# A change to a kernel

A Trainium2 kernel in raw Bass. Each change is traced through the code before it is run; then its result is given, and at the end why.

## The inputs

From the reference program:

~~~python
D_MODEL = 1024
BATCH = 1
SEQ = 256
DEPTH = 2
N_MIXERS = 2
N_META = 16
GRID_W = 64
NA_KH = 8
NA_KW = 16
NA_HEADS = 16
NA_HEAD_DIM = D_MODEL // NA_HEADS
DA_HEADS = 8
DA_HEAD_DIM = D_MODEL // (2 * DA_HEADS)
T5_BUCKETS = 32
T5_MAX_DIST = 128
Q_BLOCK = 128
D_FF = int(math.ceil(8 * D_MODEL / 3 / 128)) * 128
FFN_RES = 0.5
RMS_EPS = 1e-6
N_A_LAYERS = (DEPTH + 1) // 2
N_B_LAYERS = DEPTH // 2
DEPTH_2 = 1
CHUNK = 64
RW_HEADS = 8
RW_HEAD_DIM = 64
RW_WIDTH = RW_HEADS * RW_HEAD_DIM
RW_DECAY_LORA = 64
RW_AAA_LORA = 64
RW_GATE_LORA = 128
RW_GN_EPS = 64e-5
ML_HEADS = 4
ML_HEAD_DIM = 128
ML_WIDTH = ML_HEADS * ML_HEAD_DIM
ML_CONV = 4
ML_NORM_EPS = 1e-5
N_BRANCH = 2
PEER_HEADS = 8
PEER_KEYS = 128
PEER_EXPERTS = PEER_KEYS * PEER_KEYS
PEER_QDIM = 256
PEER_HALF = PEER_QDIM // 2
PEER_TOPK = 16
PEER_TOKEN_BLOCK = 128
RW_COLS = 3 * RW_WIDTH + RW_DECAY_LORA + RW_AAA_LORA + RW_GATE_LORA
ML_COLS = 4 * ML_WIDTH + 2 * ML_HEADS
GATE_COLS = N_BRANCH * D_MODEL
def setup_inputs(seed=0):
    out = dict(first_inputs(seed))
    for name, value in second_inputs(seed + 1).items():
        if name != "x":
            out[name + "_2"] = value
    return out
def setup_inputs(seed=0):
    import zlib
    import numpy as np
    out = dict(_drawn_inputs(seed))
    spreads = {}
    factors = {'da_subln_g': 4.03,
     'norm1_g_2': 6.213,
     'rw_a0_2': 6.694,
     'rw_k_k_2': 36.72,
     'rw_k_a_2': 5.085,
     'rw_gn_w_2': 64.0,
     'rw_gn_b_2': 64.0,
     'ml_conv_q_b_2': 200.0,
     'ml_conv_k_b_2': 200.0,
     'ml_b_i_2': 64.0,
     'ml_norm_w_2': 64.0,
     'gate_b_2': 8.0,
     'norm2_g_2': 50.24,
     'final_g_2': 21.571,
     'rw_w0_2': 4.647,
     'rw_w_up_2': 8.0,
     'ml_conv_q_w_2': 8.0,
     'ml_conv_k_w_2': 8.0,
     'ml_b_f_2': 21.501,
     'peer_w_q_2': 3.575,
     'peer_sub_keys_2': 3.46,
     'peer_u_2': 4.238,
     'peer_v_2': 3.545}
    for name, (base, spread) in spreads.items():
        noise = np.random.default_rng([zlib.crc32(name.encode()), seed]).standard_normal(out[name].shape)
        drawn = base * np.exp(spread * noise) if base else spread * noise
        out[name] = __import__('jax').numpy.asarray(drawn.astype(out[name].dtype))
    for name, factor in factors.items():
        out[name] = (out[name] * factor).astype(out[name].dtype)
    return out
~~~

## The kernel

This version passes the check below. Parts that the changes do not touch are left out, as marked.

~~~python
import math
from contextlib import ExitStack
import numpy as np
import concourse.bass as bass
from concourse import mybir
F32 = mybir.dt.float32
F32R = mybir.dt.float32r
U32 = mybir.dt.uint32
ALU = mybir.AluOpType
ACT = mybir.ActivationFunctionType
AX = mybir.AxisListType
P = 128
D = 1024
KD = D // P
SEQ = 256
META = 16
T = SEQ + META
DEPTH = 2
F = 2816
KF = F // P
# ... lines 21 to 25 left out
CH = 64
# ... lines 27 to 32 left out
Z_TILES = 46
# ... lines 34 to 37 left out
PH = 8
TOPK = 16
NKEY = 128
EARLY = 40
# ... lines 42 to 51 left out
SLOTS = 4
SLOT_COLS = 11 * P
# ... lines 54 to 62 left out
ROWS_A = {"b_v": (0, 1024), "lambda": (1024, 256)}
N_ROWS_A = 1280
class Tally:
    def __init__(self, sem):
        self.sem = sem
# ... lines 68 to 83 left out
        self.marks = marks
    def used(self, slot, turn):
        return turn * (SLOTS * self.marks // self.n) + -(-(slot + 1) * self.marks // self.n)
def plan_ring(stream):
    last, fills, first = [None] * SLOTS, [0] * SLOTS, 0
    for w in stream:
        w.first = first
        w.held = list(last)
        w.fills_before = list(fills)
        for i in range(w.n):
            last[i % SLOTS] = first + i
            fills[i % SLOTS] += 1
        first += w.n
def back(slot, turn, n):
    return (slot - n, turn) if slot >= n else (slot - n + SLOTS, turn - 1)
def outputs_of(w, kt, slot, turn):
    per_item = w.cols // P
    tiles = range(slot * per_item, (slot + 1) * per_item)
# ... lines 102 to 117 left out
def program(nc, a, out, dump=None):
    dump = dump or {}
    with ExitStack() as whole:
        def sb_in(ctx, name, shape, dt=F32):
            return ctx.enter_context(nc.sbuf_tensor(name, shape, dt))
        def tally(name):
            return Tally(whole.enter_context(nc.semaphore(name)))
        ps = whole.enter_context(nc.psum_tensor("ps", [P, 8, 512], F32))
# ... lines 126 to 128 left out
        ident = sb_in(whole, "ident", [P, P])
        ones = sb_in(whole, "ones", [P, P])
# ... lines 131 to 133 left out
        loaded = tally("loaded")
        stored = tally("stored")
        v_step, a_step, p_step = tally("v_step"), tally("a_step"), tally("p_step")
# ... lines 137 to 143 stand in the diff
        W = {name: Weights(a[name], n) for name, n in marks.items()}
        order = []
        for i in range(DEPTH):
            kind = ("na", "da")[i % 2]
# ... lines 148 to 154 left out
        def load_head(sp, w):
            for i in range(min(SLOTS, w.n)):
                if w.held[i] is not None:
                    sp.wait_ge(lo_done.sem, w.held[i] + 1)
# ... lines 159 to 179 left out
        def pe_linear(pe, w, parts, rhs, kt, ntok, nbuf, bank0=0):
            per_item, nparts = w.cols // P, parts[0].shape[1]
            for i, slot, turn in grouped(pe, w.n, SLOTS):
                pe.wait_ge(lo_done.sem, i + (w.first + 1))
                for t in range(per_item):
                    within, k = divmod(slot * per_item + t, kt)
                    m = turn * (SLOTS * per_item // kt) + within
                    bank = bank0 + within % nbuf
# ... lines 188 to 204 left out
KEY_TILES = [(0, 96), (96, 80), (176, 96)]
# ... lines 206 to 209 left out
TERMS = ((0, 0), (0, 1), (1, 0))
META_BATCHES = [(0, 12), (12, 4)]
def first_block(nc, a, env):
    whole, sb_in, ps, h2, cols, W, col, ident, ones = (
        env[x] for x in ("whole", "sb_in", "ps", "h", "cols", "W", "col", "ident", "ones"))
    ring, ring_full, hi_done, lo_done, loaded = (env[x] for x in ("ring", "ring_full", "hi_done", "lo_done", "loaded"))
    V, A = nc.vector, nc.scalar
    def flags(*names):
        own.extend(nc.alloc_semaphore(name="f_" + n) for n in names)
        return own[-len(names):]
    own = []
    stages = []
# ... lines 222 to 240 stand in the diff
    bias_in = flags("bias_in_0", "bias_in_1", "bias_in_2")
    meta_in, meta_zero, m_scored, m_shifted, m_exped, m_normed, m_turned, m_kept, m_pv, m_hi, m_lo = flags(
        "meta_in", "meta_zero", "m_scored", "m_shifted", "m_exped", "m_normed", "m_turned", "m_kept", "m_pv", "m_hi", "m_lo")
    h_in = flags("h_in_0", "h_in_1", "h_in_2", "h_in_3")
    small_in, ones_in, rows_in, v_link, lam_in, lam_out = flags("small_in", "ones_in", "rows_in", "v_link", "lam_in", "lam_out")
    o_taken, sub_squared, sub_std, sub_scaled, o_turned, late_v, warm_in = flags("o_taken", "sub_squared", "sub_std", "sub_scaled", "o_turned", "late_v", "warm_in")
    with ExitStack() as ctx:
# ... lines 248 to 250 left out
        parts = [sb_in(ctx, "w_hi", [P, SLOTS, SLOT_COLS], F32R)]
# ... lines 252 to 257 left out
        sq = sb_in(ctx, "sq", [P, KD, T])
        std, inv_h = sb_in(ctx, "std", [P, T]), sb_in(ctx, "inv_h", [P, T])
        eps = col("eps", 0)
        region = nc.sbuf_base
        rows = sb_in(ctx, "rows_a", [P, N_ROWS_A])
        qk = sb_in(ctx, "qk", [P, 2 * KD, T])
        v = sb_in(ctx, "v", [96, 3, D])
        bias = sb_in(ctx, "bias", [P, 3, 2, 352])
# ... lines 266 to 272 stand in the diff
        small = sb_in(ctx, "small", [P, 104])
        region_end = nc.sbuf_base
        top, total, inv, inv_tok = small[:, 0:6], small[:, 6:12], small[:, 12:18], small[0:96, 18:21]
# ... lines 276 to 279 left out
        at = region
        hidden, spots = [], {}
        for part in ("hi", "lo"):
# ... lines 283 to 304 left out
        def halves(t):
            return t.rearrange("p (b t) -> p b t", t=P + META)[:, :, 0:P]
# ... lines 307 to 319 stand in the diff
                    sp.wait_ge(lo_done.sem, n - SLOTS + 1)
                sp.dma_start(ring[:, n % SLOTS, 0:width[n]], source[n]).then_inc(ring_full[n % SLOTS].sem, 16)
            def bias_of(i, m):
                if m >= 3:
                    sp.wait_ge(softened, UNITS * i + 2 * m - 4)
                elif m == 0:
                    sp.wait_ge(used, first[("na_v", "da_v")[i]])
# ... lines 327 to 329 left out
            sp.dma_start(h[:, 0:2, 0:T], a["h0"][:, 0:2, :]).then_inc(h_in[0], 16)
            item(0)
            sp.dma_start(h[:, 2:4, 0:T], a["h0"][:, 2:4, :]).then_inc(h_in[1], 16)
            item(1)
            for n in (2, 3):
                sp.dma_start(h[:, 2 * n:2 * n + 2, 0:T], a["h0"][:, 2 * n:2 * n + 2, :]).then_inc(h_in[n], 16)
# ... lines 336 to 338 left out
            sp.dma_start(ident[:, :], a["ident"]).then_inc(loaded.sem, 16)
# ... lines 340 to 352 left out
        def pe_program(pe):
# ... lines 354 to 358 left out
            def sum_of(bank, row, start, stop):
                return nc.tensor.matmul(ps[:, bank, 0:row.shape[-1]], ones[:, :], row, start=start, stop=stop)
            def y_sum(b):
# ... lines 362 to 365 left out
                sum_of(6, sq[:, KD - 1, 0:ntok], False, True).then_inc(y_summed, 1)
# ... lines 367 to 369 left out
            def h_sum(b, k):
                pe.wait_ge(h_squared, KD * b + k + 1)
                mm = sum_of(7, sq[:, k, 0:stream(b)[1]], k == 0 and b == 0, k == KD - 1)
                if k == KD - 1:
                    mm.then_inc(h_summed, 1)
            def h_sum_gathered(b):
# ... lines 376 to 386 stand in the diff
            def whole_item(n, bank, ntok, rhs):
                pe.wait_ge(lo_done.sem, n + 1)
                for k in range(KD):
                    mm = products(n % SLOTS, k, k, bank, ntok, rhs, k == 0, k == KD - 1)
                mm.then_inc(used, 1)
            def side_by_side(n0, banks, k, ntok, rhs):
                for n, bank in enumerate(banks):
                    if k == 0:
                        pe.wait_ge(lo_done.sem, n0 + n + 1)
# ... lines 396 to 398 left out
            def ffn(n, b):
# ... lines 400 to 434 left out
                for i in range(2 * KD):
                    m, side = divmod(i, 2)
                    pe.wait_ge(lo_done.sem, n0 + i + 1)
                    if side == 0:
                        pe.wait_ge(taken, taken0 + m - 1 if m >= 2 else taken0 - 2 * KF + 41 + m)
                    for t in range(KF // 2):
                        k = KF // 2 * side + t
                        if m == 0:
                            pe.wait_ge(hidden_lo, KF * n + k + 1)
# ... lines 444 to 448 left out
            def attention(i, b):
                kind, local = ("na", "da")[i], i == 0
                n0 = first[f"{kind}_v"]
                def quarter_product(item, t, tile, bank, k):
                    t0, n = KEY_TILES[tile]
                    for term, (left, right) in enumerate(TERMS):
# ... lines 455 to 497 stand in the diff
                    m, tile = unit(u)
                    pe.wait_ge(taken, taken_qk + 2 * m + 2)
                    q0 = QUERY_TILES[tile][0]
# ... lines 501 to 506 stand in the diff
                        half = slice(64 * e, 64 * e + 64)
                        mm = nc.tensor.matmul(ps[:, 2 + e, 0:nk], qk[half, 2 * m, q0:q0 + P], qk[half, 2 * m + 1, key0:key0 + nk], start=True, stop=True)
                    mm.then_inc(scored, 1)
                def turn(u):
# ... lines 511 to 521 left out
                    else:
                        for j, (k0, nk) in enumerate(KEY_TILES):
                            mm = nc.tensor.transpose(ps[0:nk, 4, P * j:P * j + P], probs[:, u % 3, 0, k0:k0 + nk], ident[:, :])
                    mm.then_inc(turned, 1)
# ... lines 526 to 531 stand in the diff
                        for e in range(2):
                            for j in range(2):
                                nk = KEY_TILES[tile + j][1]
# ... lines 535 to 537 left out
                    else:
                        if u >= 1:
                            pe.wait_ge(o_taken, u)
                        if m >= 6:
                            pe.wait_ge(taken, taken_qk + 16 + 3)
# ... lines 543 to 583 left out
                                meta_turn(batch)
                            if slot == at + 2:
                                meta_pv(batch)
# ... lines 587 to 595 stand in the diff
                if local:
                    ntok = T
                    def o_step(k):
                        if k == 0:
                            pe.wait_ge(taken, taken_qk + 16)
# ... lines 601 to 651 left out
                for m in range(3, KD):
                    bank = 0 if m == 7 else m - 1
# ... lines 654 to 665 left out
        def act_program(act):
            def split_hi(n):
                if n >= n_items:
                    ahead = n - n_items
                    act.wait_ge(ring_full[ahead].sem, 16 * (W["w_in"].fills_before[ahead] + 1))
                    act.wait_ge(used, first["down_3"])
                    A.activation(w_in_parts[0][:, ahead, :], ring[:, ahead, 0:D], ACT.Copy).then_inc(hi_done.sem, 1)
                    return
                act.wait_ge(ring_full[n % SLOTS].sem, 16 * (n // SLOTS + 1))
                if n >= SLOTS:
                    act.wait_ge(used, n - SLOTS + 1)
                A.activation(parts[0][:, n % SLOTS, 0:width[n]], ring[:, n % SLOTS, 0:width[n]], ACT.Copy).then_inc(hi_done.sem, 1)
# ... lines 678 to 727 left out
            def ffn(n, b):
# ... lines 729 to 733 left out
                for i in range(2 * KF):
# ... lines 735 to 737 left out
                    if i % 2 == 0:
                        if j:
                            take_hidden(j - 1)
                        act.wait_ge(taken, taken0 + i + 1)
                        if j >= 2:
                            act.wait_ge(producted, KF * n + j - 1)
# ... lines 744 to 747 left out
                for i in range(2 * KD):
# ... lines 749 to 751 left out
                    if i + 1 < 2 * KD:
                        split_hi(n0 + i + 4)
                boundary(b + 1, n0 + 2 * KD + 3)
            def attention(i, b):
# ... lines 756 to 764 stand in the diff
                else:
                    warm(ACT.Exp)
                def exps(u):
# ... lines 768 to 772 left out
                    for e in range(2):
                        done = A.activation(probs[:, b3, e, 0:nk], logits[:, u % 2, e, 0:nk], ACT.Exp, scale=-1.0,
                                            bias=top[:, 2 * b3 + e:2 * b3 + e + 1], accum_out=total[:, 2 * b3 + e:2 * b3 + e + 1])
                    done.then_inc(exped, 1)
                def keep_turned(u):
# ... lines 778 to 781 left out
                    if local:
                        for j in range(2):
                            nk = KEY_TILES[u % 2 + j][1]
                            done = A.activation(probs_t[0:nk, u % 2, 256 * j:256 * j + 256], ps[0:nk, 4, 256 * j:256 * j + 256], ACT.Copy)
                    else:
                        outer = lambda t: t.rearrange("p (a q) -> p a q", a=4)[:, 0:3:2, :]
                        A.activation(outer(probs_t[:, u % 3, :]), outer(ps[0:96, 4, :]), ACT.Copy)
                        done = A.activation(probs_t[0:80, u % 3, P:2 * P], ps[0:80, 4, P:2 * P], ACT.Copy)
                    done.then_inc(turn_kept, 1)
                def o_hi(u):
# ... lines 792 to 800 left out
                def meta_exp(batch):
                    n = META * META_BATCHES[batch][1]
                    act.wait_ge(m_shifted, batch + 1)
                    A.activation(meta_p[:, 0, 0:n], meta_p[:, 1, 0:n], ACT.Exp, scale=-1.0).then_inc(m_exped, 1)
                def meta_keep(batch):
# ... lines 806 to 809 left out
                    A.activation(meta_t[32:32 + META, 0:n], ps[0:META, 6, 0:n], ACT.Copy).then_inc(m_kept, 1)
                def meta_hi(batch):
                    h0, nh = META_BATCHES[batch]
                    act.wait_ge(m_pv, batch + 1)
                    A.activation(o_parts[0][:, h0 // 2:(h0 + nh) // 2, META_AT:META_AT + META],
                                 ps[:, 6, 0:META * nh // 2].rearrange("p (m q) -> p m q", q=META), ACT.Copy).then_inc(m_hi, 1)
# ... lines 816 to 821 stand in the diff
                        keep_turned(slot - 3)
                    if 0 <= slot - 4 < UNITS:
                        (o_hi if local else sub_square)(slot - 4)
# ... lines 825 to 875 left out
        def dve_program(dve):
            link = Chain(dve, Tally(v_link))
            def split_lo(n):
                if n >= n_items:
                    ahead = n - n_items
                    dve.wait_ge(hi_done.sem, n + 1)
                    dve.wait_ge(h_new, KD * 5)
                    V.tensor_tensor(w_in_parts[1][:, ahead, :], ring[:, ahead, 0:D], w_in_parts[0][:, ahead, :].bitcast(F32),
                                    ALU.subtract).then_inc(lo_done.sem, 1)
                    return
                dve.wait_ge(hi_done.sem, n + 1)
                V.tensor_tensor(parts[1][:, n % SLOTS, 0:width[n]], ring[:, n % SLOTS, 0:width[n]],
                                parts[0][:, n % SLOTS, 0:width[n]].bitcast(F32), ALU.subtract).then_inc(lo_done.sem, 1)
# ... lines 889 to 893 left out
            def lower(b, k):
                stem, ntok = stream(b)
                dve.wait_ge(y_inv, b)
                dve.wait_ge(h_squared, KD * b + k + 1)
                dve.wait_ge(x_lo, KD * b + k + 1)
                V.tensor_tensor(stem[:, k, 0:ntok], stem[:, k, 0:ntok], inv_y[:, 0:ntok], ALU.mult).then_inc(h_back, 1)
            def gather_y(b, m):
                if 0 < m < KD - 1:
                    ntok = stream(b)[1]
# ... lines 903 to 915 stand in the diff
                V.tensor_tensor(sq[:, 0:4, 0:ntok], sq[:, 0:4, 0:ntok], sq[:, 4:8, 0:ntok], ALU.add).then_inc(h_gathered, 1)
                dve.wait_ge(h_gathered, gathered_by(b) - 1)
                V.tensor_tensor(sq[:, 0:2, 0:ntok], sq[:, 0:2, 0:ntok], sq[:, 2:4, 0:ntok], ALU.add).then_inc(h_gathered, 1)
            def boundary(b, n_next):
# ... lines 920 to 927 left out
                def new_h(k):
# ... lines 929 to 935 left out
                    if b == 5:
                        add = V.tensor_tensor(to_rows(h2[:, k, :]), by_columns(y[:, k, 0:SEQ]),
                                              halves(h[:, k, :]).rearrange("p b (c r) -> p b c r", r=4), ALU.add)
                    else:
                        add = V.tensor_tensor(stem[:, k, 0:ntok], y[:, k, 0:ntok], stem[:, k, 0:ntok], ALU.add)
                    add.then_inc(h_new, 1)
                def new_x(k):
                    dve.wait_ge(x_hi, KD * b + k + 1)
                    V.scalar_tensor_tensor(out=x[1][:, k, 0:ntok], in0=stem[:, k, 0:ntok], scalar=col(g_in(b)[0], g_in(b)[1] + k),
                                           in1=x[0][:, k, 0:ntok].bitcast(F32), op0=ALU.mult, op1=ALU.subtract).then_inc(x_lo, 1)
# ... lines 946 to 948 left out
                for k in range(KD):
                    new_x(k)
                    if b == 0 and k in FIRST_SPLITS:
# ... lines 952 to 964 stand in the diff
                dve.wait_ge(h_std, b + 1)
                V.reciprocal(inv_h[:, 0:ntok], inv_h[:, 0:ntok]).then_inc(h_inv, 1)
                dve.wait_ge(h_inv, b + 1)
            def take_y(b, m, bank, weight, shift):
                ntok, g = stream(b)[1], col(g_out(b)[0], g_out(b)[1] + m)
                dve.wait_ge(y_squared, KD * (b - 1) + m + 1)
                if shift is None:
                    V.tensor_scalar(y[:, m, 0:ntok], ps[:, bank, 0:ntok], g, weight, ALU.mult, ALU.mult).then_inc(taken, 1)
                else:
                    V.tensor_scalar(y[:, m, 0:ntok], ps[:, bank, 0:ntok], shift, g, ALU.add, ALU.mult).then_inc(taken, 1)
            def ffn(n, b):
                ntok = tokens_of(n)
                n0, taken0 = first[f"gate_up_{n}"], taken_before[f"gate_up_{n}"]
                def hidden_rest(j):
                    dve.wait_ge(hidden_hi, KF * n + j + 1)
# ... lines 980 to 1005 left out
                for i in range(2 * KD):
# ... lines 1007 to 1009 left out
                    if i + 1 < 2 * KD:
                        split_lo(n0 + i + 4)
                boundary(b + 1, n0 + 2 * KD + 3)
            def attention(i, b):
# ... lines 1014 to 1046 stand in the diff
                    lam_rows = rows[:, ROWS_A["lambda"][0]:ROWS_A["lambda"][0] + 256].rearrange("p (a b c) -> p a b c", a=2, b=2)
                    link(V.tensor_tensor(sq[:, 0, 0:128].rearrange("p (a c) -> p a c", a=2), lam_rows[:, :, 0, :], lam_rows[:, :, 1, :], ALU.mult))
                    link(V.tensor_reduce(lam[:, 0:2], sq[:, 0, 0:128].rearrange("p (a c) -> p a c", a=2), AX.X, ALU.add))
# ... lines 1050 to 1055 left out
                def take_qk(slot):
                    m, key = divmod(slot, 2)
                    dve.wait_ge(used, n0 + slot + 1)
                    src = ps[:, slot % 2, 0:T]
                    if local:
                        V.tensor_tensor(qk[:, slot, :], src, inv_h[:, :], ALU.mult).then_inc(q_scaled, 1)
# ... lines 1062 to 1067 left out
                def soften(u):
# ... lines 1069 to 1076 left out
                    for e in range(2):
                        add = bias[:, m % 3, tile, 176 * e:176 * e + 176] if local else bias[:, m % 3, tile, 0:T]
                        done = V.tensor_tensor_reduce(out=logits[:, u % 2, e, 0:nk], in0=ps[:, 2 + e, 0:nk], in1=add, scale=-1.0, scalar=3.0e38, op0=ALU.add, op1=ALU.min,
# ... lines 1080 to 1096 left out
                def o_lo(u):
# ... lines 1098 to 1130 left out
                for slot in range(21 if local else 16):
# ... lines 1132 to 1137 left out
                    if 0 <= slot - 2 < UNITS:
                        soften(slot - 2)
                    if local and slot in (12, 16):
# ... lines 1141 to 1146 stand in the diff
                        norm(slot - 2)
                    if local:
                        for batch, at in enumerate((12, 16)):
                            if slot == at:
                                meta_norm(batch)
                            if slot == at + 2:
                                meta_lo(batch)
                if not local:
# ... lines 1155 to 1160 stand in the diff
                            dve.wait_ge(used, late0 + 2)
                        V.tensor_scalar(v[0:n, tile, 768:1024], ps[0:n, LATE_BANKS[tile], 0:256], inv_tok[0:n, tile:tile + 1], None, ALU.mult).then_inc(taken, 1)
                    def inverse_root(heads, batch):
                        dve.wait_ge(sub_std, batch + 1)
                        link(V.reciprocal(sub_inv[:, :, heads], sub_root[:, :, heads]))
                    def scale_heads(quarter):
                        two = slice(2 * quarter, 2 * quarter + 2)
                        for tile in range(2):
                            part = o_tok[:, tile, 256 * quarter:256 * quarter + 256].rearrange("p (m c) -> p m c", c=P)
                            done = V.tensor_tensor(part, part, sub_inv[:, tile, two].unsqueeze(2).broadcast_to([P, 2, P]), ALU.mult)
                        done.then_inc(sub_scaled, 1)
# ... lines 1172 to 1281 left out
def mixers(nc, a, env, keep, past_inputs):
    whole, sb_in, ps, h, cols, W, col, ident, ones = (
        env[x] for x in ("whole", "sb_in", "ps", "h", "cols", "W", "col", "ident", "ones"))
    ring, ring_full, hi_done, lo_done, load_stage = (env[x] for x in ("ring", "ring_full", "hi_done", "lo_done", "load_stage"))
    V, A = nc.vector, nc.scalar
    w = W["w_in"]
    DV = P + 1
    AFTER, NOT_BEFORE, LEVEL, LEVEL_T, EYE = 0, 1, 2, 8, 9
    H4 = [P, 4, SEQ]
    def flags(*names):
        return [whole.enter_context(nc.semaphore("x_" + n)) for n in names]
    used, taken, x_hi, x_lo, squared, summed, rooted, inv_done, consts_in, link_v, link_a, zeroed = flags(
# ... lines 1294 to 1348 left out
        def over(name, shape, at, dt=F32):
            return nc.alloc_sbuf_tensor_at(name, shape, dt, offset=at)
        y_first, inv_first, parts = env["handed"]
# ... lines 1352 to 1354 left out
        sq = over("sq_b", [P, KD, SEQ], base + KD * T * 4)
# ... lines 1356 to 1375 left out
        gif, lf, tmp, bcum, wgt, row_max, m_in_own, m_out_own, m_t, inter, floor, k_w, den, inv_den, inv_tok = (small[:, n, 0:8] for n in range(15))
# ... lines 1377 to 1384 left out
        before, until = ld[:, :, :, 0:CH], ld[:, :, :, 1:CH + 1]
# ... lines 1386 to 1706 left out
            def split_hi(n):
                if n >= w.n:
                    return
                act.wait_ge(ring_full[n % SLOTS].sem, 16 * (w.fills_before[n % SLOTS] + n // SLOTS + 1))
                if n >= N_SPLIT:
                    act.wait_ge(used, n - N_SPLIT + 1)
                A.activation(parts[0][:, n % N_SPLIT, :], ring[:, n % SLOTS, 0:D], ACT.Copy).then_inc(hi_done.sem, 1)
# ... lines 1714 to 1914 left out
            def split_lo(n):
                if n >= w.n:
                    return
                dve.wait_ge(hi_done.sem, w.first + n + 1)
                V.tensor_tensor(parts[1][:, n % N_SPLIT, :], ring[:, n % SLOTS, 0:D], parts[0][:, n % N_SPLIT, :].bitcast(F32),
                                ALU.subtract).then_inc(lo_done.sem, 1)
# ... lines 1921 to 2300 left out
def project(nc, a, env, y, gates, inputs, past_inputs, parts):
    whole, sb_in, ps, h, W, col, ones = (env[x] for x in ("whole", "sb_in", "ps", "h", "W", "col", "ones"))
    ring, ring_full, hi_done, lo_done, load_stage, loaded = (env[x] for x in ("ring", "ring_full", "hi_done", "lo_done", "load_stage", "loaded"))
    V, A = nc.vector, nc.scalar
    w = W["project"]
    NB = PROJECT_AHEAD
    def flags(*names):
        return [whole.enter_context(nc.semaphore("j_" + n)) for n in names]
    used, gated, merged_sum, merged_hi, merged_lo, h_new, x_hi, x_lo, squared, summed, rooted, inv_done, q_taken, tok_ready, tok_hi = flags(
        "used", "gated", "merged_sum", "merged_hi", "merged_lo", "h_new", "x_hi", "x_lo", "squared", "summed", "rooted", "inv_done",
        "q_taken", "tok_ready", "tok_hi")
# ... lines 2312 to 2321 left out
        sq = sb_in(c, "sq_q", [P, KD, SEQ])
# ... lines 2323 to 2390 left out
            def split_hi(n):
                if n >= w.n:
                    return
                act.wait_ge(ring_full[n % SLOTS].sem, 16 * (w.fills_before[n % SLOTS] + n // SLOTS + 1))
                if n >= NB:
                    act.wait_ge(used, n - NB + 1)
                A.activation(parts[0][:, n % NB, :], ring[:, n % SLOTS, 0:D], ACT.Copy).then_inc(hi_done.sem, 1)
# ... lines 2398 to 2423 left out
            def split_lo(n):
                if n >= w.n:
                    return
                dve.wait_ge(hi_done.sem, w.first + n + 1)
                V.tensor_tensor(parts[1][:, n % NB, :], ring[:, n % SLOTS, 0:D], parts[0][:, n % NB, :].bitcast(F32), ALU.subtract).then_inc(lo_done.sem, 1)
# ... lines 2429 to 2498 left out
def peer(nc, a, out, env, save, inputs, past_inputs):
    sb_in, tally, ps, h, ring, W, ident, ones = (env[x] for x in ("sb_in", "tally", "ps", "h", "ring", "W", "ident", "ones"))
    loaded, stored, v_step, mm_done, evac = (env[x] for x in ("loaded", "stored", "v_step", "mm_done", "evac"))
    ring_full, load_stage = (env[x] for x in ("ring_full", "load_stage"))
    lo_done, hi_done = env["lo_done"], env["hi_done"]
    take_hi, take_lo, pe_linear, col = (env[x] for x in ("take_hi", "take_lo", "pe_linear", "col"))
    V, A = nc.vector, nc.scalar
    SETS = 2 * PH
    SEL = PH * TOPK
    TERMS = ((0, 0), (0, 1), (1, 0))
    def flags(*names):
        return [tally("peer_" + n) for n in names]
    with ExitStack() as ctx:
# ... lines 2512 to 2555 left out
        with nc.Block() as block:
# ... lines 2557 to 2655 left out
            def _(dve):
# ... lines 2657 to 2661 left out
                for tb in range(2):
# ... lines 2663 to 2688 left out
                    for passes, src in ((0, cand), (8, cand_rest)):
# ... lines 2690 to 2693 left out
                        for hd in range(PH):
                            last = V.max_index(pos[:, hd, lo], best[:, tb, hd, lo], src[:, hd, :])
                            if passes == 0:
                                last = V.match_replace(cand_rest[:, hd, :], best[:, tb, hd, lo], cand[:, hd, :], -3.0e38)
# ... lines 2698 to 2716 left out
                for tb in range(2):
                    last = V.tensor_tensor(sel[:, tb, 2, :].rearrange("p (h k) -> p h k", h=PH), best[:, tb, :, :],
# ... lines 2719 to 2733 left out
                def take_mid(s):
                    dve.wait_ge(mid_gelu.sem, s + 1)
                    at = gates_before(s)
                    if at:
                        done = gate_map[:, EARLY + s, 0:at]
# ... lines 2739 to 2760 left out
        with ExitStack() as c:
            parts = [sb_in(c, f"v_gated_{part}", [P, 2, D], F32R) for part in ("hi", "lo")]
# ... lines 2763 to 2830 left out
def weight_tiles(w):
    k, n = w.shape
    return w.reshape(k // P, P, n // P, P).transpose(2, 1, 0, 3)
def stream_items(w, outputs_per_item):
    t = weight_tiles(w)
    n, _, k, _ = t.shape
    return t.reshape(n // outputs_per_item, outputs_per_item, P, k * P).transpose(0, 2, 1, 3).reshape(
        n // outputs_per_item, P, outputs_per_item * k * P)
def half_output_items(w):
# ... lines 2840 to 2847 stand in the diff
    return np.arange(SEQ).reshape(SEQ // GRID, GRID).T.reshape(-1)
def t5_buckets():
    order = grid_order()
    pos = np.concatenate([META + order[0:P], np.arange(META), META + order[P:]])
# ... lines 2852 to 2856 left out
def host_arrays(i):
# ... lines 2858 to 2862 left out
    for layer in range(DEPTH):
        for f in range(2):
            n = 2 * layer + f
            g, u = weight_tiles(i["ffn_w_gate"][layer, f]), weight_tiles(i["ffn_w_up"][layer, f])
            out[f"gate_up_{n}"] = con(np.stack([g, u], 1).reshape(2 * KF, P, KD * P))
            out[f"down_{n}"] = con(half_output_items(i["ffn_w_down"][layer, f]))
    for kind in ("na", "da"):
# ... lines 2870 to 2879 stand in the diff
    start = np.clip(column - WIN_W // 2, 0, GRID - WIN_W)
    seen = (column[None, :] >= start[:, None]) & (column[None, :] < start[:, None] + WIN_W)
    dy = row[None, :] - row[:, None] + WIN_H - 1
# ... lines 2883 to 2910 left out
def second_arrays(i, out):
# ... lines 2912 to 2932 left out
    row, column = np.arange(CH)[:, None], np.arange(CH)[None, :]
# ... lines 2934 to 2941 left out
    at = np.arange(P)
# ... lines 2943 to 2958 left out
~~~

## The check

Each version is built for the chip and then run in the instruction-level simulator with its race detector on. The run must end, and the outputs must be finite and agree with the reference within bounds. A version can fail by a data race, a semaphore race, a deadlock, NaN or inf, wrong values, a read of memory that it has not written, or a refusal by the build. The simulator fills memory that was never written with NaN and refuses most reads of bytes that still belong to an earlier tile.

## Change 1, to the kernel above

~~~diff
--- before.py
+++ after.py
@@ -137,7 +137,7 @@
         mm_done, evac = tally("mm_done"), tally("evac")
         hi_done, lo_done = tally("hi_done"), tally("lo_done")
         squared, summed, var_ready, std_ready = (tally(x) for x in ("squared", "summed", "var_ready", "std_ready"))
-        marks = {"na_qk": 16, "na_v": 8, "na_o": 8, "da_qk": 20, "da_v": 4, "da_o": 8, "w_in": Z_TILES,
+        marks = {"na_qk": 16, "na_v": 8, "na_o": 8, "da_qk": 18, "da_v": 6, "da_o": 8, "w_in": Z_TILES,
                  "project": 32, "peer_u_early": EARLY, "peer_u_mid": MID, "peer_v": NKEY}
         for n in range(2 * DEPTH):
             marks[f"gate_up_{n}"], marks[f"down_{n}"] = 2 * KF, 2 * KD
@@ -222,19 +222,20 @@
     for i, kind in enumerate(("na", "da")):
         stages += [f"gate_up_{2 * i}", f"down_{2 * i}", f"{kind}_v", f"{kind}_qk", f"{kind}_o", f"gate_up_{2 * i + 1}", f"down_{2 * i + 1}"]
     first = {name: W[name].first for name in stages}
-    qk_items = (first["na_qk"], first["da_qk"] + 2)
+    qk_items = (first["na_qk"], first["da_qk"])
     n_items = sum(W[name].n for name in stages)
     width = [W[name].cols for name in stages for _ in range(W[name].n)]
     source = [W[name].ap[n] for name in stages for n in range(W[name].n)]
     taken_before, count = {}, 0
     for name in stages:
         taken_before[name] = count
-        count += {"gate": 2 * KF, "down": KD, "na_v": 6, "da_v": 6, "na_q": 16, "da_q": 19, "na_o": KD, "da_o": KD}[name[:4]]
+        count += {"gate": 2 * KF, "down": KD, "na_v": 8, "da_v": 6, "na_q": 16, "da_q": 19, "na_o": KD, "da_o": KD}[name[:4]]
     used, taken = flags("used", "taken")
     (y_squared, y_summed, y_std, y_inv, h_new, x_hi, x_lo, h_squared, h_summed, h_std, h_inv) = flags(
         "y_squared", "y_summed", "y_std", "y_inv", "h_new", "x_hi", "x_lo", "h_squared", "h_summed", "h_std", "h_inv")
     h_raised, h_back, y_gathered, h_gathered, eps_squared = flags("h_raised", "h_back", "y_gathered", "h_gathered", "eps_squared")
     silued, producted, hidden_hi, hidden_lo = flags("silued", "producted", "hidden_hi", "hidden_lo")
+    v_turned, v_kept = flags("v_turned", "v_kept")
     (inv_turned, inv_kept, q_scaled, scored, softened, exped, summed_up, normed, turned, turn_kept, pv_done, o_hi_done, o_lo_done) = flags(
         "inv_turned", "inv_kept", "q_scaled", "scored", "softened", "exped", "summed_up", "normed", "turned", "turn_kept", "pv_done",
         "o_hi_done", "o_lo_done")
@@ -266,7 +267,9 @@
         logits = sb_in(ctx, "logits", [P, 2, 2, T])
         probs = sb_in(ctx, "probs", [P, 3, 2, T])
         probs_t = sb_in(ctx, "probs_t", [96, 3, 512])
-        o_parts = [sb_in(ctx, f"o_{part}", [P, KD, T], F32R) for part in ("hi", "lo")]
+        o_parts = [sb_in(ctx, "o_hi", [P, KD, T], F32R)]
+        v_t = nc.alloc_sbuf_tensor_at("v_t", [P, KD, T], F32, offset=nc.sbuf_base)
+        o_parts.append(sb_in(ctx, "o_lo", [P, KD, T], F32R))
         meta_bias = sb_in(ctx, "meta_bias", [META, NA_HEADS * META])
         meta_t = sb_in(ctx, "meta_t", [80, 12 * META])
         meta_p = sb_in(ctx, "meta_p", [META, 2, 12 * META])
@@ -307,13 +310,20 @@
         def unit(u):
             return u // 2, u % 2
         LATE_BANKS = (6, 7, 0)
+        V_ITEMS = (8, 6)
+        def turned_place(local, side, tile):
+            if side == 0:
+                return 2 + tile, 0, 4
+            if local:
+                return 5 + tile, 0, 4
+            return (5, 0, 2) if tile == 0 else (5, 256, 2) if tile == 1 else (7, 0, 2)
         FIRST_SPLITS = {0: 0, 2: 1, 7: 2}
         FIRST_TILES = ((0, (0, 1, 2)), (1, (0, 1, 2)), (0, (3, 4, 5, 6, 7)), (1, (3, 4, 5, 6, 7)), (2, range(KD)))
         EARLY_HEADS = 6
         def gathered_by(b):
-            return sum(KD - 1 if n in (1, 4) else 2 for n in range(1, b + 1))
+            return 2 * b
         def ahead_of(b):
-            return 3 if b in (1, 4) else 2
+            return 2
         def sp_program(sp):
             def item(n):
                 if n >= SLOTS:
@@ -376,11 +386,8 @@
                 ntok = stream(b)[1]
                 eps_sum(b)
                 pe.wait_ge(h_gathered, gathered_by(b))
-                if b in (1, 4):
-                    sum_of(7, sq[:, 0, 0:ntok], False, True).then_inc(h_summed, 1)
-                else:
-                    sum_of(7, sq[:, 0, 0:ntok], False, False)
-                    sum_of(7, sq[:, 1, 0:ntok], False, True).then_inc(h_summed, 1)
+                sum_of(7, sq[:, 0, 0:ntok], False, False)
+                sum_of(7, sq[:, 1, 0:ntok], False, True).then_inc(h_summed, 1)
             def keep_busy():
                 for _ in range(8):
                     nc.tensor.matmul(ps[:, 7, 0:P], ones[:, :], ones[:, :], start=True, stop=True)
@@ -455,43 +462,33 @@
                         mm = nc.tensor.matmul(ps[0:n, bank, 0:256], x[left][:, k, t0:t0 + n], parts[right][:, item % SLOTS, 256 * t:256 * t + 256],
                                               start=(k == 0 and term == 0), stop=(k == KD - 1 and term == 2))
                     return mm
-                for item in range(8 if local else 6):
-                    side, pair = divmod(item, 4)
-                    pe.wait_ge(lo_done.sem, n0 + item + 1)
-                    if not local and side:
-                        for t in range(4):
-                            for tile in range(3):
-                                mm = quarter_product(n0 + item, t, tile, 3 + tile, 4 * pair + t)
-                        mm.then_inc(used, 1)
-                    for t in range(2 if local or not side else 0):
-                        k = 2 * pair + t
-                        if side == 0 and k:
-                            pe.wait_ge(x_lo, KD * b + k + 1)
-                        def v_product(tile, left, right, start=False, stop=False):
-                            t0, n = KEY_TILES[tile]
-                            return nc.tensor.matmul(ps[0:n, 3 * side + tile, :], x[left][:, k, t0:t0 + n],
-                                                    parts[right][:, (n0 + item) % SLOTS, 512 * t:512 * t + 512], start=start, stop=stop)
-                        if item == 0 and k == 0:
-                            pe.wait_ge(x_hi, KD * b + 1)
-                            for tile in range(3):
-                                v_product(tile, 0, 0, start=True)
-                                v_product(tile, 0, 1)
-                            pe.wait_ge(x_lo, KD * b + 1)
-                            for tile in range(3):
-                                mm = v_product(tile, 1, 0)
-                        else:
-                            for tile in range(3):
-                                for term, (left, right) in enumerate(TERMS):
-                                    mm = v_product(tile, left, right, start=(k == 0 and term == 0), stop=(k == KD - 1 and term == 2))
-                        if t == 1:
+                for k in range(KD):
+                    pe.wait_ge(x_hi, KD * b + k + 1)
+                    for m in range(3):
+                        if k == 0:
+                            pe.wait_ge(lo_done.sem, n0 + m + 1)
+                        for left in range(2):
+                            nc.tensor.matmul(ps[:, m, 0:T], parts[left][:, (n0 + m) % SLOTS, k * P:(k + 1) * P], x[0][:, k, 0:T],
+                                             start=(k == 0 and left == 0), stop=False)
+                    pe.wait_ge(x_lo, KD * b + k + 1)
+                    for m in range(3):
+                        mm = nc.tensor.matmul(ps[:, m, 0:T], parts[0][:, (n0 + m) % SLOTS, k * P:(k + 1) * P], x[1][:, k, 0:T],
+                                              start=False, stop=(k == KD - 1))
+                        if k == KD - 1:
                             mm.then_inc(used, 1)
-                    if item == 3:
+                for m in range(3, V_ITEMS[i]):
+                    if m >= 6:
+                        pe.wait_ge(taken, taken_before[f"{kind}_v"] + m - 5)
+                    whole_item(n0 + m, m % 6, T, x)
+                    if m == 3:
                         h_sum_gathered(b)
-                    if item == (5 if local else 4):
-                        pe.wait_ge(h_inv, b + 1)
-                        for tile, (t0, n) in enumerate(KEY_TILES):
-                            mm = nc.tensor.matmul(ps[0:n, 6, tile:tile + 1], inv_h[0:1, t0:t0 + n], ones[0:1, 0:1], start=True, stop=True)
-                        mm.then_inc(inv_turned, 1)
+                def turn_v(side):
+                    pe.wait_ge(taken, taken_before[f"{kind}_v"] + (5 if side == 0 else V_ITEMS[i]))
+                    for tile, (t0, n) in enumerate(KEY_TILES):
+                        bank, at, heads = turned_place(local, side, tile)
+                        for m in range(heads):
+                            mm = nc.tensor.transpose(ps[0:n, bank, at + P * m:at + P * m + P], v_t[:, 4 * side + m, t0:t0 + n], ident[:, :])
+                        mm.then_inc(v_turned, 1)
                 base = UNITS * i
                 taken_v, taken_qk = taken_before[f"{kind}_v"], taken_before[f"{kind}_qk"]
                 def scores(u):
@@ -501,6 +498,8 @@
                     key0, nk = NA_KEYS[tile] if local else (0, T)
                     if u >= 1:
                         pe.wait_ge(softened, base + u)
+                    else:
+                        pe.wait_ge(v_kept, 6 * i + 3)
                     if local and u in (11, 15):
                         pe.wait_ge(m_shifted, 1 + u // 15)
                     for e in range(2):
@@ -526,6 +525,8 @@
                 def pv(u):
                     m, tile = unit(u)
                     pe.wait_ge(turn_kept, base + u + 1)
+                    if u == 0:
+                        pe.wait_ge(v_kept, 6 * i + 6)
                     if local:
                         if u >= 1:
                             pe.wait_ge(o_lo_done, u)
@@ -587,9 +588,16 @@
                 n0 = qk_items[i]
                 if i == 0:
                     pe.wait_ge(loaded.sem, 16)
+                turn_v(0)
                 for slot in range(16):
-                    pe.wait_ge(taken, taken_v + 3 if slot < 2 else taken_qk + slot - 1)
+                    pe.wait_ge(taken, taken_v + (7 if local else 1) + slot if slot < 2 else taken_qk + slot - 1)
                     whole_item(n0 + slot, slot % 2, T, x)
+                    if slot == 0:
+                        turn_v(1)
+                        if not local:
+                            for tile, (t0, n) in enumerate(KEY_TILES):
+                                mm = nc.tensor.matmul(ps[0:n, 6, tile:tile + 1], inv_h[0:1, t0:t0 + n], ones[0:1, 0:1], start=True, stop=True)
+                            mm.then_inc(inv_turned, 1)
                     beside(slot)
                 n0, taken0 = first[f"{kind}_o"], taken_before[f"{kind}_o"]
                 side_banks = (0, 1, 7)
@@ -756,9 +764,14 @@
                 kind, local = ("na", "da")[i], i == 0
                 base = UNITS * i
                 n0 = first[f"{kind}_v"]
-                for item in range(3, 8 if local else 6):
-                    split_hi(n0 + item + 4)
+                for m in range(2, V_ITEMS[i]):
+                    split_hi(n0 + m + 4)
                 n0 = qk_items[i]
+                def keep_v(side):
+                    for tile, (_t0, n) in enumerate(KEY_TILES):
+                        bank, at, heads = turned_place(local, side, tile)
+                        act.wait_ge(v_turned, 6 * i + 3 * side + tile + 1)
+                        A.activation(v[0:n, tile, 512 * side:512 * side + P * heads], ps[0:n, bank, at:at + P * heads], ACT.Copy).then_inc(v_kept, 1)
                 if not local:
                     act.wait_ge(lam_in, 1)
                     A.activation(lam[:, 4:6], lam[:, 2:4], ACT.Exp).then_inc(lam_out, 1)
@@ -816,6 +829,8 @@
                 for slot in range(21 if local else 16):
                     if slot < 16:
                         split_hi(n0 + slot + 4)
+                    if not local and slot < 2:
+                        keep_v(slot)
                     if 0 <= slot - 2 < UNITS:
                         exps(slot - 2)
                     if 0 <= slot - 3 < UNITS:
@@ -903,13 +918,6 @@
                     if m > 1:
                         dve.wait_ge(y_gathered, (KD - 2) * (b - 1) + m - 1)
                     V.tensor_tensor(sq[:, 0, 0:ntok], sq[:, 0, 0:ntok], sq[:, m, 0:ntok], ALU.add).then_inc(y_gathered, 1)
-            def gather_h(b, k):
-                if k > 0:
-                    done = gathered_by(b - 1) + k - 1
-                    dve.wait_ge(h_squared, KD * b + k + 1)
-                    if k > 1:
-                        dve.wait_ge(h_gathered, done)
-                    V.tensor_tensor(sq[:, 0, 0:T], sq[:, 0, 0:T], sq[:, k, 0:T], ALU.add).then_inc(h_gathered, 1)
             def gather_h_at_once(b):
                 ntok = stream(b)[1]
                 dve.wait_ge(h_squared, KD * (b + 1))
@@ -952,13 +960,9 @@
                         split_lo(FIRST_SPLITS[k])
                     if b and k + 2 < KD:
                         new_h(k + 2)
-                    if b in (1, 4) and k:
-                        gather_h(b, k - 1)
-                    if k == (KD - 1 if b in (0, 2, 3, 5) else 3):
+                    if k == KD - 1:
                         split_lo(n_next)
-                if b in (1, 4):
-                    gather_h(b, KD - 1)
-                elif b:
+                if b:
                     gather_h_at_once(b)
                 for n in range(n_next + 1, n_next + 1 + ahead_of(b)):
                     split_lo(n)
@@ -1014,33 +1018,21 @@
                 kind, local = ("na", "da")[i], i == 0
                 base = UNITS * i
                 n0, taken0 = first[f"{kind}_v"], taken_before[f"{kind}_v"]
-                def take_v(tile, side):
-                    n = KEY_TILES[tile][1]
-                    dst, src, scale = v[0:n, tile, 512 * side:512 * side + 512], ps[0:n, 3 * side + tile, :], inv_tok[0:n, tile:tile + 1]
-                    if not local and side:
-                        dst, src = v[0:n, tile, 512:768], ps[0:n, 3 + tile, 0:256]
-                    if local:
-                        at = ROWS_A["b_v"][0] + 512 * side
-                        V.scalar_tensor_tensor(out=dst, in0=src, scalar=scale, in1=rows[0:n, at:at + 512], op0=ALU.mult, op1=ALU.add).then_inc(taken, 1)
-                    else:
-                        V.tensor_scalar(dst, src, scale, None, ALU.mult).then_inc(taken, 1)
-                turned_at = 6 if local else 5
-                for item in range(3, 8 if local else 6):
-                    if item == turned_at:
-                        dve.wait_ge(inv_turned, i + 1)
-                        V.tensor_copy(inv_tok[:, 0:3], ps[0:96, 6, 0:3]).then_inc(inv_kept, 1)
-                    if local or item < turned_at:
-                        split_lo(n0 + item + 4)
-                    if item == turned_at:
-                        dve.wait_ge(inv_kept, i + 1)
-                        dve.wait_ge(rows_in, 16 * (i + 1))
-                        for tile in range(3):
-                            take_v(tile, 0)
-                    if not local and item == turned_at:
-                        split_lo(n0 + item + 4)
-                dve.wait_ge(used, n0 + (8 if local else 6))
-                for tile in range(3):
-                    take_v(tile, 1)
+                def keep_v(side):
+                    for tile, (_t0, n) in enumerate(KEY_TILES):
+                        bank, at, heads = turned_place(local, side, tile)
+                        row = ROWS_A["b_v"][0] + 512 * side
+                        dve.wait_ge(v_turned, 6 * i + 3 * side + tile + 1)
+                        V.tensor_tensor(v[0:n, tile, 512 * side:512 * side + P * heads], ps[0:n, bank, at:at + P * heads],
+                                        rows[0:n, row:row + P * heads], ALU.add).then_inc(v_kept, 1)
+                for m in range(V_ITEMS[i]):
+                    dve.wait_ge(used, n0 + m + 1)
+                    V.tensor_tensor(v_t[:, m, :], ps[:, m % 6, 0:T], inv_h[:, :], ALU.mult).then_inc(taken, 1)
+                    if m >= 2:
+                        split_lo(n0 + m + 4)
+                dve.wait_ge(rows_in, 16 * (i + 1))
+                if local:
+                    keep_v(0)
                 if local:
                     V.memset(meta_t[:, :], 0.0).then_inc(meta_zero, 1)
                 else:
@@ -1141,6 +1133,11 @@
                         meta_shift(slot // 16)
                     if slot < 16:
                         split_lo(n0 + slot + 4)
+                    if local and slot == 0:
+                        keep_v(1)
+                    if not local and slot == 0:
+                        dve.wait_ge(inv_turned, 1)
+                        V.tensor_copy(inv_tok[:, 0:3], ps[0:96, 6, 0:3]).then_inc(inv_kept, 1)
                     if 0 <= slot - 4 < UNITS:
                         (o_lo if local else take_o)(slot - 4)
                     if 0 <= slot - 2 < UNITS:
@@ -1155,6 +1152,8 @@
                     late0 = qk_items[1] + 16
                     def take_late_v(tile):
                         n = KEY_TILES[tile][1]
+                        if tile == 0:
+                            dve.wait_ge(inv_kept, 1)
                         if tile < 2:
                             dve.wait_ge(late_v, tile + 1)
                         else:
@@ -2840,8 +2839,6 @@
     t = weight_tiles(w)
     n, _, k, _ = t.shape
     return t.reshape(n, P, 2, k // 2 * P).transpose(0, 2, 1, 3).reshape(2 * n, P, k // 2 * P)
-def token_major_items(w):
-    return w.reshape(4, 2, P, 2, 512).transpose(3, 0, 2, 1, 4).reshape(8, P, 1024)
 def columns(v):
     return v.reshape(-1, P).T
 def grid_order():
@@ -2870,10 +2867,10 @@
         w = i[f"{kind}_w_qkv"][0]
         qk = np.stack([weight_tiles(w[:, 0:D]), weight_tiles(w[:, D:2 * D])], 1)
         qk = qk.reshape(2 * KD, P, KD * P)
-        v = token_major_items(w[:, 2 * D:])
+        v = weight_tiles(w[:, 2 * D:]).reshape(KD, P, KD * P)
         if kind == "da":
-            quarters = w[:, 2 * D + 512:].reshape(2, 4, P, 2, 256).transpose(3, 0, 2, 1, 4).reshape(4, P, 1024)
-            qk, v = np.concatenate([quarters[0:2], qk, quarters[2:4]], 0), v[0:4]
+            late = w[:, 2 * D + 768:].reshape(2, 4, P, 256).transpose(0, 2, 1, 3).reshape(2, P, 1024)
+            qk, v = np.concatenate([qk, late], 0), v[0:6]
         out[f"{kind}_qk"], out[f"{kind}_v"] = con(qk), con(v)
         out[f"{kind}_o"] = con(stream_items(i[f"{kind}_w_o"][0], 1))
     row, column = order // GRID, order % GRID
~~~

### Trace

1. The hunks in order.
 - marks: da_qk 20→18, da_v 4→6.
 - qk_items[1] loses its +2; `taken` count of na_v 6→8; new semaphores v_turned, v_kept.
 - v_t [P, KD, T] F32 is placed at the base where o_lo is allocated next.
 - V_ITEMS and turned_place; gathered_by becomes 2*b, ahead_of becomes 2.
 - PE: one form of h_sum_gathered; v is computed column-major in banks 0..5, then turned by transposes; new waits in scores, pv and the slot loop.
 - ACT: split_hi from m=2, and keep_v for da. DVE: gather_h removed; v_t scaling, keep_v for na, inv_tok copy moved into slot 0.
 - Host: v as weight tiles; da late columns as two items.

2. Item counts. na: 8+16. da: 6+18=24, as 4+20 before. The late items were at index 18, 19 of da_qk, with qk_items first+2; now 16, 17, and `late0 = qk_items[1] + 16` lands there. `late` is (2,4,P,256) transposed to (2,P,4,256), and quarter_product reads `256 * t`. weight_tiles gives [n,P,k,P], so an item's columns `k * P:(k + 1) * P` are the stationary block for k. Values match.

3. Do the splits still run without a gap? ffn splits up to `n0 + i + 4` with i=14, which is v item 2. The boundary gets n_next = v item 3 and splits 3, then 4 and 5 (ahead 2). Attention on both engines takes m=2.. giving 6..11 for na and 6..9 for da. The slot loop starts at qk+4, which is v+12 and v+10. No index is skipped or doubled on DVE. The ACT boundary body is left out; its printed attention loop starts at 6 as DVE's does.

4. Can the v phase deadlock? split_hi(v+4) waits `used` v+1 and v+5 waits v+2; both come from the first three items, which need only x_hi, x_lo and lo_done of items 0..2. PE m=3 needs lo of item 3, split at k==7. Then h_sum_gathered waits h_gathered 2*b, which DVE raises before splitting 4 and 5. Next DVE waits h_std and h_inv; ACT can produce h_std after h_summed. DVE m=2 splits item 6 (hi waits used v+3). PE m=6 needs lo item 6 and taken v+1; m=7 needs lo 7, split at DVE m=3. Last trip, m=7: split 11 waits used v+8, which item 7 gives. The chain ends.

5. Are h_gathered's numbers right? Each b≥1 makes two increments, so after b they total 2b; the mid wait `gathered_by(b) - 1` is the first of the two. Two rows sq 0 and 1 are summed, the second with stop and the increment. Removing gather_h removes its own h_squared waits; gather_h_at_once waits all of them with `KD * (b + 1)`.

6. inv_h before its first read: the v_t multiply follows `dve.wait_ge(h_inv, b + 1)` at the boundary's end. The PE wait on h_inv is gone; the da matmul reading inv_h comes after turn_v(1), which waits for `taken` v+6, a later DVE increment. That orders it.

7. PSUM banks while v is built. m%6 uses banks 0..5, then for na 0 and 1 again. m=6 waits taken v+1, m=7 waits v+2: each bank is emptied first. turn_v(0) writes 2, 3, 4 after taken v+5, so m=2,3,4 have been read. Slot 0 uses bank 0 after v+7 (na) or v+1 (da), and slot 1 bank 1 after v+8 or v+2: right in both kinds. turn_v(1) waits for all v items, hence bank 5 is free; bank 7's sum was read before h_std, hence before inv_h and `taken`.

8. Does da bank 5 collide? Tiles 0 and 1 of side 1 share it at columns 0 and 256, and v_turned rises per tile. ACT waiting for 10 could read tile 0 while PE writes tile 1; the Trainium skill's PSUM page counts disjoint columns of one bank and quadrant as a collision. But keep_v(1) runs at ACT slot 1, after split_hi(n0+5), whose `act.wait_ge(used, n - SLOTS + 1)` is n0+2. That is PE's slot 1 item, issued after the whole of turn_v(1). The TensorE page states that matmuls complete in program order, so tile 1 has landed.

9. Does side 0 collide, or na side 1? There one tile has one bank (2,3,4 and 5,6,7), so reading a tile while the next is written is a different bank.

10. Reuse of banks 2 to 7 after the turning. scores(0) writes 2 and 3 behind `v_kept, 6 * i + 3`, and the probs transposes in bank 4 follow it. pv(0) waits 6*i+6. For na, meta work in bank 6 follows many softened waits, each later on DVE than keep_v(1). da late bank 6 comes after the inv_tok copy at DVE slot 0, before any soften. Calls of keep_busy on bank 7 are left out.

11. Can keep_v stall? na side 0: PE turn_v(0) needs only taken v+5 and ident. na side 1 at DVE slot 0: PE runs item 0 and turn_v(1) needing taken v+8, already given. da at ACT slots 0 and 1: used n0+1 and n0+2 need lo items split earlier. v_turned counts six per layer, matching `6 * i + 3 * side + tile + 1`.

12. v_t on o_lo's bytes. v_t is written after used v+1, when PE has finished the earlier down product. It is last read by turn_v(1). o_lo follows pv, and pv(0) follows v_kept 6*i+6, so all transposes are complete. v_t adds no bytes to the stack, since o_lo covers exactly the same 8704 per partition.

13. Operands. Transposes take [128, n] F32 and ident into [n, 128]; keep_v adds PSUM to SBUF rows at partition 0; one PSUM input only. rows are awaited by rows_in before keep_v(0). inv_tok is copied at da slot 0, with inv_kept 1 awaited before the late v. da columns 0:768 carry inv_h, 768:1024 inv_tok: no column is scaled twice.

14. No fault was followed to a failure. The riskiest access is ACT's da read of bank 5 beside the second tile's transposes, closed by the `used` wait inside split_hi. The left-out ACT boundary and keep_busy calls leave some doubt. The forecast is that the version passes.

Verdict before the run: it passes the check (chance of passing: 81 in 100).

### Result

The version deadlocked.

~~~text
DeadlockException: Deadlock detected!
simulate(): machine quiescent with 13 timeline(s) still parked — deadlock:
  Core 0: SP waits for PL, PL waits for SP.
  The program has branches, so an instruction said to be still to come may never run.
  Core 0: SP is stuck at I-14801 (EventSemaphore, just after kernel.py:154): barrier_Pool_Activation_PE_DVE_SP_release (Sem97) is 0 and must be >= 1. PL I-14804 (EventSemaphore, just before kernel.py:1229) would add 4, but comes 1 instruction after I-14803, where PL is stuck; 5 more instructions would add to it.
  Core 0: PL is stuck at I-14803 (EventSemaphore, just before kernel.py:1229): barrier_Pool_Activation_PE_DVE_SP_gather (Sem96) is 1 and must be >= 4. SP I-14813 (Drain, just before kernel.py:1409) would add 1, but comes 1 instruction after I-14801, where SP is stuck; 22 more instructions would add to it.
  Core 0: DVE is stuck at I-14772 (EventSemaphore, just before kernel.py:898): hi_done (Sem111) is 304 and must be >= 305. ACT I-12079 (Activation, kernel.py:680) would add 1, but comes 1 instruction after I-12078, where ACT is stuck; 181 more instructions would add to it.
  Core 0: ACT is stuck at I-12078 (EventSemaphore, just before kernel.py:680): ring_full_0 (Sem100) is 1232 and must be >= 1248. SP I-14871 (DMACopy, kernel.py:154) would add 16, but comes 17 instructions after I-14801, where SP is stuck; 9 more instructions would add to it.
  ... the rest is left out
~~~

## Trying a fix

ACT is stuck at ring_full_0, 1232 of 1248; DVE's hi_done, 304 of 305, only follows it. The first block has 304 items in 4 slots, so w_in's first fill of slot 0 is number 77: 1232. split_hi's n >= n_items branch asks fills_before[0] + 1 = 78. plan_ring restarts every stage at slot 0 (`fills[i % SLOTS]`), while the block fills n % SLOTS over all stages. Marks 6 and 18 give slots 0 and 1 seven fills, slots 2 and 3 five, instead of six each; slots 2 and 3 would therefore be awaited one fill early. A repair must keep each first-block stage a multiple of SLOTS. Packing v items 4 and 5 ahead of da_qk keeps their global indices.

~~~diff
--- before.py
+++ after.py
@@ -138,5 +138,5 @@
         hi_done, lo_done = tally("hi_done"), tally("lo_done")
         squared, summed, var_ready, std_ready = (tally(x) for x in ("squared", "summed", "var_ready", "std_ready"))
-        marks = {"na_qk": 16, "na_v": 8, "na_o": 8, "da_qk": 18, "da_v": 6, "da_o": 8, "w_in": Z_TILES,
+        marks = {"na_qk": 16, "na_v": 8, "na_o": 8, "da_qk": 20, "da_v": 4, "da_o": 8, "w_in": Z_TILES,
                  "project": 32, "peer_u_early": EARLY, "peer_u_mid": MID, "peer_v": NKEY}
         for n in range(2 * DEPTH):
@@ -223,5 +223,5 @@
         stages += [f"gate_up_{2 * i}", f"down_{2 * i}", f"{kind}_v", f"{kind}_qk", f"{kind}_o", f"gate_up_{2 * i + 1}", f"down_{2 * i + 1}"]
     first = {name: W[name].first for name in stages}
-    qk_items = (first["na_qk"], first["da_qk"])
+    qk_items = (first["na_qk"], first["da_qk"] + 2)
     n_items = sum(W[name].n for name in stages)
     width = [W[name].cols for name in stages for _ in range(W[name].n)]
@@ -2871,5 +2871,5 @@
         if kind == "da":
             late = w[:, 2 * D + 768:].reshape(2, 4, P, 256).transpose(0, 2, 1, 3).reshape(2, P, 1024)
-            qk, v = np.concatenate([qk, late], 0), v[0:6]
+            qk, v = np.concatenate([v[4:6], qk, late], 0), v[0:4]
         out[f"{kind}_qk"], out[f"{kind}_v"] = con(qk), con(v)
         out[f"{kind}_o"] = con(stream_items(i[f"{kind}_w_o"][0], 1))
~~~

All first-block counts are multiples of four again, so w_in's fills_before is 76 in every slot and its waits are 1232. The da items stay in the order six v, sixteen qk, two late, so V_ITEMS, late0 and the taken counts still fit, and no space changes. The block's engines had already reached the w_in splits. A wrong value or a race in the new v path could still show later; that is the main risk. Chance of passing: 86 in 100.

The patched version passed the check.

The run confirms that with 20 and 4 the wait of `w_in` is met; the patched version was not run on a chip. It cures the fault and keeps the column-major v, giving up the split into 18 and 6. "A repair must keep each first-block stage a multiple of SLOTS" is too strong: `plan_ring` could count first-block slots by global index.

## Why change 1 failed

A wait for a ring fill is right only if the planner's count of fills in that slot equals the loader's. That rule comes from the code: `plan_ring` counts within a weight, the first block over all its weights. Before the change every count in that block was a multiple of four, so both gave the same slots. A chip would hang too (not run): the next fill of slot 0 is issued only after a barrier that ACT, stuck at this wait, never joins. The waits for slots 2 and 3 ask for one fill too few, but ACT never gets to them.

The trace in hindsight. No step visited `plan_ring`. Step 2 stopped at "6+18=24, as 4+20 before", assuming that an equal total leaves the ring unchanged, though four divides neither new count.

Step 3's "No index is skipped or doubled on DVE" and step 4's "The chain ends" follow the splits into and through the attention phases only, not on to the w_in items at the block's end. The printed `split_hi` branch for `n >= n_items` reads `W["w_in"].fills_before[ahead]`; setting that wait beside the fills really made would have shown the stall. Step 14's "No fault was followed to a failure" rests on that gap; its forecast of a pass is false, and so is its choice of da bank 5 as the riskiest access. The patched version leaves the v path followed in steps 6 to 12 as it was.

To carry over. When a change alters how many items a weight puts through a shared ring, recompute every per-slot fill count derived from it, and test whether the planner's slot index and the loader's still agree when a count is no multiple of the ring size, even if the total is unchanged.
